# A change to a kernel

A Trainium2 kernel in Tile. Each change is traced through the code before it is run; then its result is given, and at the end why.

## The inputs

From the reference program:

~~~python
D_MODEL = 1024
BATCH = 1
SEQ = 2048
DEPTH = 1
CHUNK = 64
N_META = 16
Q_BLOCK = 128
D_MIX = D_MODEL
D_POOL = D_MIX // 2
POOL_WINDOWS = (2, 4, 8, 16)
N_POOL_GROUPS = len(POOL_WINDOWS)
POOL_GROUP = D_POOL // N_POOL_GROUPS
N_HEADS = 4
QK_NOPE = 128
QK_ROPE = 64
V_HEAD = 128
D_ATTN = N_HEADS * V_HEAD
Q_LORA = 256
KV_LORA = 128
ROPE_THETA = 10000.0
EPS = 1e-6
SPLIT_POINTS = (D_POOL, 2 * D_POOL, 2 * D_POOL + Q_LORA,
                2 * D_POOL + Q_LORA + KV_LORA,
                2 * D_POOL + Q_LORA + KV_LORA + QK_ROPE)
D_IN = 2 * D_POOL + Q_LORA + KV_LORA + QK_ROPE + D_ATTN
kernel_name = "hymba_pool_mla_hybrid"
_drawn_inputs = setup_inputs
def setup_inputs(seed: int = 0) -> dict:
    key = jax.random.key(seed)
    ks = jax.random.split(key, 16)
    f32 = jnp.float32
    def nrm(k, shape, scale):
        return jax.random.normal(k, shape, f32) * scale
    return {
        "x": nrm(ks[0], (BATCH, SEQ, D_MODEL), 1.0),
        "meta_tokens": nrm(ks[1], (N_META, D_MODEL), 1.0),
        "norm_g": 1.0 + nrm(ks[2], (DEPTH, D_MODEL), 0.02),
        "w_in": nrm(ks[3], (DEPTH, D_MODEL, D_IN), D_MODEL ** -0.5),
        "q_norm_g": 1.0 + nrm(ks[4], (DEPTH, Q_LORA), 0.02),
        "w_q_b": nrm(ks[5], (DEPTH, Q_LORA, N_HEADS * (QK_NOPE + QK_ROPE)), Q_LORA ** -0.5),
        "kv_norm_g": 1.0 + nrm(ks[6], (DEPTH, KV_LORA), 0.02),
        "w_kv_b": nrm(ks[7], (DEPTH, KV_LORA, N_HEADS * (QK_NOPE + V_HEAD)), KV_LORA ** -0.5),
        "pool_w": nrm(ks[8], (DEPTH, N_POOL_GROUPS, POOL_GROUP, POOL_GROUP), POOL_GROUP ** -0.5),
        "pool_scale": 1.0 + nrm(ks[9], (DEPTH, D_POOL), 0.02),
        "w_out": nrm(ks[10], (DEPTH, D_MIX, D_MODEL), D_MIX ** -0.5),
        "final_norm_g": 1.0 + nrm(ks[11], (D_MODEL,), 0.02),
    }
def setup_inputs(seed=0):
    import zlib
    import numpy as np
    out = dict(_drawn_inputs(seed))
    spreads = {}
    factors = {'meta_tokens': 5.875,
     'norm_g': 5.569,
     'q_norm_g': 8.0,
     'kv_norm_g': 8.0,
     'pool_scale': 8.0,
     'final_norm_g': 2.827}
    for name, (base, spread) in spreads.items():
        noise = np.random.default_rng([zlib.crc32(name.encode()), seed]).standard_normal(out[name].shape)
        drawn = base * np.exp(spread * noise) if base else spread * noise
        out[name] = __import__('jax').numpy.asarray(drawn.astype(out[name].dtype))
    for name, factor in factors.items():
        out[name] = (out[name] * factor).astype(out[name].dtype)
    return out
~~~

## The kernel

This version passes the check below.

~~~python
from contextlib import ExitStack
import numpy as np
import concourse.bass as bass
import concourse.tile as tile
from concourse import mybir
from concourse.masks import make_identity
F32 = mybir.dt.float32
F32R = mybir.dt.float32r
F16 = mybir.dt.float16
AF = mybir.ActivationFunctionType
ALU = mybir.AluOpType
AX = mybir.AxisListType
P = 128
D = 1024
SEQ = 2048
META = 16
L = SEQ + META
H = 4
CH = 64
NCH = SEQ // CH
KT = D // P
NJ = (L + P - 1) // P
G = 256
NG = SEQ // G
EPS = 1e-6
ALPHA = float(192.0 ** -0.5)
WINDOWS = (2, 4, 8, 16)
SP = float(2.0 ** 14)
SV = float(2.0 ** 8)
UNSCALE = float(2.0 ** -23)
KLO = 1024
A_ROWS = (0, 1, 1, 1, 1, 1, 1, 1, 1, 1, 1, 1, 1)
A_BUFS = (2, 2, 4)
A_LAG = (2, 0)
B1_BUFS = (2, 2, 4)
B1_LAG = (3, 1)
B2_BUFS = (2, 2, 4)
B2_LAG = (3, 1)
NS = 6
HL_PIECE = 512
QB = "m"
HOIST = 2
XAT = 1
WDVE = (10, 0, 0)
STRICT = 0
WPIECE = 256
ORDER = (5, 6, 7, 4)
QG0 = 14
QP = 3
QP2 = 15
C1W = 2
C1_AT = 12
def f(ap):
    return ap.bitcast(F32)
def hymba(tc, hT, hcat, tab, w_tok, w_m, w_out, wqT, wqr, wkT, wv, pool_w,
          gains, gkv, gfin, out):
    nc = tc.nc
    es = ExitStack()
    PSUM = bass.MemoryType.PSUM
    def open_pool(name, bufs=1, side=None, space=None):
        kw = dict(name=name, bufs=bufs)
        if not space:
            kw["reuse_waits"] = "tile"
        if side:
            kw["side"] = side
        if space:
            kw["space"] = space
        cm = tc.tile_pool(**kw)
        return cm, cm.__enter__()
    def close_pool(cm):
        cm.__exit__(None, None, None)
    ps_cm, psp = open_pool("psp", space=PSUM)
    def bank(tag, name):
        return psp.tile([P, 512], F32, name=name, tag=tag, bufs=NS if tag == "s" else 8 - NS)
    dr_cm, drp = open_pool("drp", space=bass.MemoryType.DRAM)
    const_cm, cp = open_pool("const", side="left")
    ident = cp.tile([P, P], F32, name="ident")
    make_identity(nc, ident)
    expo = cp.tile([P, 2], F32, name="expo")
    nc.gpsimd.memset(expo, -0.5)
    inv2 = cp.tile([P, 2], F32, name="inv2")
    nc.gpsimd.memset(inv2[:, 0:1], 1.0 / 256.0)
    nc.gpsimd.memset(inv2[:, 1:2], 1.0 / 128.0)
    gains_t = cp.tile([P, KT + 2 + 1 + H], F32, name="gains_t")
    nc.scalar.dma_start(out=gains_t, in_=gains)
    gin_t, gq_t, gkv_t, psc_t = gains_t[:, 0:8], gains_t[:, 8:10], gains_t[:, 10:11], gains_t[:, 11:15]
    warm = cp.tile([P, 1], F32, name="warm")
    nc.scalar.activation(out=warm, in_=expo[:, 0:1], func=AF.Exp)
    psh_t = cp.tile([P, H], F32, name="psh_t")
    nc.vector.tensor_scalar(out=psh_t, in0=psc_t, scalar1=0.5, scalar2=None, op0=ALU.mult)
    rall = cp.tile([P, 18], F32, name="rall")
    nc.gpsimd.memset(rall, 1.0)
    ca_cm, cap = open_pool("ca", side="left")
    kv_cm, kv = open_pool("kv", side="left")
    klo = kv.tile([P, 2, 2, KLO + META], F32R, name="klo")
    kx_cm, kx = open_pool("kx", side="right")
    khi = kx.tile([P, 2, 2, L - KLO], F32R, name="khi", tag="khi", bufs=1, padded_shape=[P, 2, 2, 1088])
    vh = kv.tile([P, NJ, P], F16, name="vh")
    vl = kv.tile([P, NJ, P], F16, name="vl")
    nc.gpsimd.memset(vh[:, NJ - 1, :], 0.0)
    nc.gpsimd.memset(vl[:, NJ - 1, :], 0.0)
    weh = kv.tile([P, 2, H, P], F32R, name="weh")
    wel = kv.tile([P, 2, H, P], F32R, name="wel")
    wrh = kv.tile([P, 2, G], F32R, name="wrh")
    wrl = kv.tile([P, 2, G], F32R, name="wrl")
    wvh = kv.tile([P, H, P], F32R, name="wvh")
    wvl = kv.tile([P, H, P], F32R, name="wvl")
    gqa = kv.tile([P, 2], F32, name="gqa")
    gks = kv.tile([P, 1], F32, name="gks")
    q_cm, qp = open_pool("qp", side="left")
    a_cm, ap = open_pool("ph0", side="right")
    s_cm, at = open_pool("attA", side="right")
    xb = {}
    def load_tile(j, parts=1):
        c0 = j * P
        T = min(P, L - c0)
        raw = ap.tile([P, KT, P], F32, name=f"raw{j}", tag="raw", bufs=2)
        xb[j] = (T, raw)
        kk = KT // parts
        for k in range(0, KT, kk):
            nc.sync.dma_start(out=raw[:, k:k + kk, :T], in_=hT[:, k:k + kk, c0:c0 + T])
            yield
    def load_rest(j):
        c0 = j * P
        T, raw = xb[j]
        xt = ap.tile([P, D], F32, name=f"xt{j}", tag="xt", bufs=2)
        nc.sync.dma_start(out=xt[:T], in_=hcat[c0:c0 + T, :])
        tb = ap.tile([P, 2, 64], F32, name=f"tb{j}", tag="tb", bufs=3)
        nc.sync.dma_start(out=tb[:T], in_=tab[c0:c0 + T].rearrange("t (a b) -> t a b", a=2))
        xb[j] = (T, raw, xt, tb)
    wth = ap.tile([P, KT, 448], F32R, name="wth")
    wtl = ap.tile([P, KT, 448], F32R, name="wtl")
    first = [load_tile(0, 4), load_tile(1, 4)]
    for k in range(0, KT, 2):
        wpool, wtag, wbufs = ((ap, "xt", 2), (qp, "oh", 1), (ap, "xt", 2), (qp, "ol", 1))[k // 2]
        wraw = wpool.tile([P, 2, 448], F32, name=f"wraw{k}", tag=wtag, bufs=wbufs, padded_shape=[P, 2, 512])
        if k == 0:
            nc.sync.dma_start(out=wraw[:, 0], in_=w_tok[:, 0])
            for x in first:
                next(x)
            nc.sync.dma_start(out=wraw[:, 1], in_=w_tok[:, 1])
        else:
            nc.sync.dma_start(out=wraw, in_=w_tok[:, k:k + 2])
            for x in first:
                next(x)
        for e in range(2):
            nc.scalar.mul(out=wth[:, k + e], in_=wraw[:, e], mul=gin_t[:, k + e:k + e + 1])
            nc.vector.scalar_tensor_tensor(out=wtl[:, k + e], in0=wraw[:, e], scalar=gin_t[:, k + e:k + e + 1],
                                           in1=f(wth[:, k + e]), op0=ALU.mult, op1=ALU.subtract)
    load_rest(0)
    load_rest(1)
    cq = {}
    def cq_parts(t0, n):
        parts = []
        t = max(t0, META)
        while t < t0 + n:
            r = t - META
            s = r // 512
            e = min(t0 + n, META + (s + 1) * 512)
            if s not in cq:
                cq[s] = cap.tile([P, 2, 512], F32, name=f"cq{s}", tag="ca", bufs=5)
            parts.append((s, r - s * 512, t - t0, e - t))
            t = e
        return parts
    p0 = {}
    def phase0(js):
        for j in js:
            p0[j] = (ap.tile([P, KT, P], F32R, name=f"xh{j}", tag="xh", bufs=2),
                     ap.tile([P, KT, P], F32R, name=f"xl{j}", tag="xl", bufs=2),
                     bank("s", f"tok{j}"))
        kk = 8 // len(js) // len(js)
        for k in range(0, KT, kk):
            for j in js:
                T, raw = xb[j][:2]
                xh, xl, ps = p0[j]
                nc.scalar.copy(out=xh[:, k:k + kk, :T], in_=raw[:, k:k + kk, :T])
                nc.vector.tensor_sub(out=xl[:, k:k + kk, :T], in0=raw[:, k:k + kk, :T], in1=f(xh[:, k:k + kk, :T]))
        for k in range(KT):
            for j in js:
                T = xb[j][0]
                xh, xl, ps = p0[j]
                for i, (a, w) in enumerate(((xh, wth), (xh, wtl), (xl, wth))):
                    nc.tensor.matmul(ps[:T, :448], lhsT=a[:, k, :T], rhs=w[:, k], start=k + i == 0, stop=k == KT - 1 and i == 2)
    def post0(j):
        T, raw, xt, tb = xb.pop(j)
        ps = p0.pop(j)[2]
        r = rall[:T, j:j + 1]
        ss = ap.tile([P, 1], F32, name=f"ss{j}", tag="ss", bufs=3)
        nc.scalar.activation(out=xt[:T], in_=xt[:T], func=AF.Square, accum_out=ss[:T])
        nc.gpsimd.tensor_scalar(out=ss[:T], in0=ss[:T], scalar1=1.0 / D, scalar2=EPS, op0=ALU.mult, op1=ALU.add)
        nc.gpsimd.tensor_tensor(out=r, in0=ss[:T], in1=expo[:T, 0:1], op=ALU.pow)
        s2 = ap.tile([P, 256], F32, name=f"s2{j}", tag="s2", bufs=1)
        st = ap.tile([P, 2], F32, name=f"st{j}", tag="st", bufs=3)
        nc.scalar.activation(out=s2[:T], in_=ps[:T, 0:256], func=AF.Square, scale=r, accum_out=st[:T, 0:1])
        nc.scalar.activation(out=s2[:T, :P], in_=ps[:T, 256:384], func=AF.Square, scale=r, accum_out=st[:T, 1:2])
        nc.gpsimd.tensor_tensor(out=st[:T], in0=st[:T], in1=inv2[:T], op=ALU.mult)
        nc.gpsimd.tensor_scalar(out=st[:T], in0=st[:T], scalar1=EPS, scalar2=None, op0=ALU.add)
        nc.gpsimd.tensor_tensor(out=st[:T], in0=st[:T], in1=expo[:T], op=ALU.pow)
        nc.gpsimd.tensor_scalar(out=st[:T], in0=st[:T], scalar1=r, scalar2=1.0, op0=ALU.mult, op1=ALU.mult)
        u = ap.tile([P, 512], F32, name=f"u{j}", tag="u", bufs=2)
        ra = ap.tile([P, 2, 64], F32, name=f"ra{j}", tag="ra", bufs=2)
        kr = ps[:T, 384:448]
        nc.vector.scalar_tensor_tensor(out=ra[:T, 0], in0=kr, scalar=r, in1=tb[:T, 0], op0=ALU.mult, op1=ALU.mult)
        nc.vector.scalar_tensor_tensor(out=ra[:T, 1, 0:32], in0=ps[:T, 416:448], scalar=r, in1=tb[:T, 1, 0:32], op0=ALU.mult, op1=ALU.mult)
        nc.vector.scalar_tensor_tensor(out=ra[:T, 1, 32:64], in0=ps[:T, 384:416], scalar=r, in1=tb[:T, 1, 32:64], op0=ALU.mult, op1=ALU.mult)
        nc.gpsimd.tensor_tensor(out=u[:T, 384:512].rearrange("p (a b) -> p a b", a=2),
                                in0=ra[:T, 0:1].broadcast_to([T, 2, 64]), in1=ra[:T, 1:2].broadcast_to([T, 2, 64]), op=ALU.add)
        nc.vector.tensor_scalar(out=u[:T, 0:256], in0=ps[:T, 0:256], scalar1=st[:T, 0:1], scalar2=None, op0=ALU.mult)
        nc.vector.tensor_scalar(out=u[:T, 256:384], in0=ps[:T, 256:384], scalar1=st[:T, 1:2], scalar2=None, op0=ALU.mult)
        nc.scalar.mul(out=vh[:T, j], in_=u[:T, 256:384], mul=SV)
        nc.vector.scalar_tensor_tensor(out=vl[:T, j], in0=u[:T, 256:384], scalar=SV, in1=vh[:T, j], op0=ALU.mult, op1=ALU.subtract)
        pt = bank("s", f"pt{j}").rearrange("p (a b) -> p a b", a=4)
        for a in range(4):
            nc.tensor.transpose(out=pt[:, a, :T], in_=u[:T, a * P:(a + 1) * P], identity=ident[:T, :T])
        c0 = j * P
        for (s, r0, o2, n2) in cq_parts(c0, T):
            nc.vector.tensor_copy(out=cq[s][:, :, r0:r0 + n2], in_=pt[:, 0:2, o2:o2 + n2])
        for t, b0, b1 in ((klo, 0, KLO + META), (khi, KLO, L)):
            lo, hi = max(c0, b0), min(c0 + T, b1)
            if lo < hi:
                dst, src = t[:, :, :, lo - b0:hi - b0], pt[:, 2:4, lo - c0:hi - c0]
                nc.scalar.copy(out=dst[:, 0], in_=src)
                nc.vector.tensor_sub(out=dst[:, 1], in0=src, in1=f(dst[:, 0]))
    def prep_attention():
        gk_bc = ap.tile([P, P], F32, name="gk_bc", tag="u", bufs=2, padded_shape=[P, 512])
        nc.scalar.dma_start(out=gk_bc, in_=gkv.partition_broadcast(P))
        wk_r = ap.tile([P, H, P], F32, name="wk_r", tag="u", bufs=2)
        nc.scalar.dma_start(out=wk_r, in_=wkT.rearrange("p (h c) -> p h c", h=H))
        wq_r = ap.tile([P, H, 256], F32, name="wq_r", tag="xt", bufs=2)
        nc.scalar.dma_start(out=wq_r, in_=wqT.rearrange("p (h i) -> p h i", h=H))
        wr_r = ap.tile([P, 2, 256], F32, name="wr_r", tag="raw", bufs=2, padded_shape=[P, 2, 512])
        nc.scalar.dma_start(out=wr_r, in_=wqr)
        wv_r = ap.tile([P, H, P], F32, name="wv_r", tag="raw", bufs=2, padded_shape=[P, KT, P])
        nc.scalar.dma_start(out=wv_r, in_=wv.rearrange("p (h d) -> p h d", h=H))
        nc.vector.tensor_scalar(out=gqa, in0=gq_t, scalar1=ALPHA, scalar2=None, op0=ALU.mult)
        nc.vector.tensor_scalar(out=gks, in0=gkv_t, scalar1=UNSCALE, scalar2=None, op0=ALU.mult)
        nc.vector.tensor_tensor(out=wk_r, in0=wk_r, in1=gk_bc.rearrange("p (o c) -> p o c", o=1).broadcast_to([P, H, P]), op=ALU.mult)
        for i in range(2):
            pw = bank("m", f"we{i}").rearrange("p (h c) -> p h c", h=H)
            for h in range(H):
                nc.tensor.matmul(pw[:, h], lhsT=wq_r[:, h, i * P:(i + 1) * P], rhs=wk_r[:, h], start=True, stop=True)
            nc.scalar.mul(out=weh[:, i], in_=pw, mul=gqa[:, i:i + 1])
            nc.vector.scalar_tensor_tensor(out=wel[:, i], in0=pw, scalar=gqa[:, i:i + 1], in1=f(weh[:, i]), op0=ALU.mult, op1=ALU.subtract)
            nc.scalar.mul(out=wrh[:, i], in_=wr_r[:, i], mul=gqa[:, i:i + 1])
            nc.vector.scalar_tensor_tensor(out=wrl[:, i], in0=wr_r[:, i], scalar=gqa[:, i:i + 1], in1=f(wrh[:, i]), op0=ALU.mult, op1=ALU.subtract)
        nc.scalar.mul(out=wvh, in_=wv_r, mul=gks[:, 0:1])
        nc.vector.scalar_tensor_tensor(out=wvl, in0=wv_r, scalar=gks[:, 0:1], in1=f(wvh), op0=ALU.mult, op1=ALU.subtract)
    qs = {}
    def qprep(g):
        c, o = cq[g // 2], (g % 2) * G
        ch = qp.tile([P, 2, G], F32R, name=f"ch{g}", tag="ch", bufs=1)
        cl = qp.tile([P, 2, G], F32R, name=f"cl{g}", tag="cl", bufs=1)
        nc.scalar.copy(out=ch, in_=c[:, :, o:o + G])
        nc.vector.tensor_sub(out=cl, in0=c[:, :, o:o + G], in1=f(ch))
        qh = qp.tile([P, 4, H, CH], F32R, name=f"qh{g}", tag="qh", bufs=2)
        ql = qp.tile([P, 4, H, CH], F32R, name=f"ql{g}", tag="ql", bufs=2)
        qr = qp.tile([P, 4, H, CH], F32R, name=f"qr{g}", tag="qr", bufs=2)
        for hp in range(2):
            ps = bank(QB, f"qa{g}_{hp}").rearrange("p (h c t) -> p h c t", h=2, c=4)
            for h2 in range(2):
                h = 2 * hp + h2
                i = 0
                for k in range(2):
                    for (w, x) in ((weh, ch), (wel, ch), (weh, cl)):
                        nc.tensor.matmul(ps[:, h2].rearrange("p c t -> p (c t)"), lhsT=w[:, k, h], rhs=x[:, k], start=i == 0, stop=i == 5)
                        i += 1
            dst = qh[:, :, 2 * hp:2 * hp + 2].rearrange("p c h t -> p h c t")
            nc.scalar.copy(out=dst, in_=ps)
            nc.vector.tensor_sub(out=ql[:, :, 2 * hp:2 * hp + 2].rearrange("p c h t -> p h c t"), in0=ps, in1=f(dst))
        tb = qp.tile([P, 2, 2, 64], F32, name=f"qtb{g}", tag="qtb", bufs=2)
        nc.sync.dma_start(out=tb, in_=tab[META + g * G:META + (g + 1) * G].rearrange("(s t) (a b) -> t s a b", s=2, a=2))
        ps = bank(QB, f"qp{g}")
        for s in range(2):
            i = 0
            for k in range(2):
                for (x, w) in ((ch, wrh), (ch, wrl), (cl, wrh)):
                    nc.tensor.matmul(ps[:, s * 256:(s + 1) * 256], lhsT=x[:, k, s * P:(s + 1) * P], rhs=w[:, k], start=i == 0, stop=i == 5)
                    i += 1
        p5 = ps.rearrange("p (s h d) -> p s h d", s=2, h=H)
        ra = qp.tile([P, 2, H, 64], F32, name=f"qra{g}", tag="ch", bufs=1)
        rb = qp.tile([P, 2, H, 64], F32, name=f"qrb{g}", tag="cl", bufs=1)
        for s in range(2):
            p4, cos, sin = p5[:, s], tb[:, s, 0:1], tb[:, s, 1:2]
            nc.vector.tensor_tensor(out=ra[:, s], in0=p4, in1=cos.broadcast_to([P, H, 64]), op=ALU.mult)
            nc.vector.tensor_tensor(out=rb[:, s, :, 0:32], in0=p4[:, :, 32:64], in1=sin[:, :, 0:32].broadcast_to([P, H, 32]), op=ALU.mult)
            nc.vector.tensor_tensor(out=rb[:, s, :, 32:64], in0=p4[:, :, 0:32], in1=sin[:, :, 32:64].broadcast_to([P, H, 32]), op=ALU.mult)
            nc.gpsimd.tensor_tensor(out=ra[:, s], in0=ra[:, s], in1=rb[:, s], op=ALU.add)
        pt = bank(QB, f"qt{g}").rearrange("p (s j c t) -> p s j c t", s=2, j=2, c=2)
        for s in range(2):
            for j in range(2):
                nc.tensor.transpose(out=pt[:, s, j].rearrange("p c t -> p (c t)"), in_=ra[:, s, 2 * j:2 * j + 2].rearrange("p a b -> p (a b)"), identity=ident)
        for s in range(2):
            for e in range(2):
                dst = qr[:, 2 * s:2 * s + 2, e::2].rearrange("p c h t -> p h c t")
                src = pt[e * 64:(e + 1) * 64, s]
                nc.scalar.copy(out=dst[0:64], in_=src)
                nc.vector.tensor_sub(out=dst[64:128], in0=src, in1=f(dst[0:64]))
        qs[g] = (qh, ql, qr)
    pts = {}
    seen = []
    lastq = [None]
    def scores(c, p, pool, bufs):
        qh, ql, qr = qs[c // 4]
        cc = c % 4
        n = META + CH * (c + 1)
        npad = (n + P - 1) // P * P
        nmax = META + CH * (bufs[0] + 1)
        ntm = (nmax + P - 1) // P
        blocks = []
        for t, b0, b1 in ((klo, 0, n),) if n <= KLO + META else ((klo, 0, KLO), (khi, KLO, n)):
            m = b1 - b0
            nb = (m + 511) // 512
            per = (m // 16 + nb - 1) // nb * 16
            blocks += [(o + b0, min(per, m - o), t, o) for o in range(0, m, per)]
        nb = len(blocks)
        st = qp.tile([P, 16], F32, name=f"st{c}_{p}", tag="st", bufs=6)
        mx, sm = st[:, 0:nb], st[:, 5:5 + nb]
        nm, tot, rs, ri = st[:, 10:11], st[:, 11:12], st[:, 12:13], st[:, 13:14]
        def q(t, rows=P):
            return t[:rows, cc, 2 * p:2 * p + 2].rearrange("p h t -> p (h t)")
        pss = []
        for bi, (o, w, kt, ko) in enumerate(blocks):
            ps = bank("s", f"s{c}_{p}_{bi}")
            sl = slice(ko, ko + w)
            nc.tensor.matmul(ps[:, :w], lhsT=q(qh), rhs=kt[:, 0, 0, sl], start=True, stop=False)
            nc.tensor.matmul(ps[:, :w], lhsT=q(qh), rhs=kt[:, 1, 0, sl], start=False, stop=False)
            nc.tensor.matmul(ps[:, :w], lhsT=q(ql), rhs=kt[:, 0, 0, sl], start=False, stop=False)
            nc.tensor.matmul(ps[:, :w], lhsT=q(qr), rhs=kt[:, 0, 1, sl], start=False, stop=False)
            lastq[0] = nc.tensor.matmul(ps[:, :w], lhsT=q(qr, 64), rhs=kt[:64, 1, 1, sl], start=False, stop=True)
            if nb > 1:
                nc.vector.reduce_max(out=mx[:, bi:bi + 1], in_=ps[:, :w], axis=AX.X)
            else:
                nc.vector.reduce_max(out=nm, in_=ps[:, :w], axis=AX.X, negate=True)
            pss.append(ps)
        if nb > 1:
            nc.vector.reduce_max(out=nm, in_=mx, axis=AX.X, negate=True)
        def get_pt():
            return pool.tile([P, 2 * npad // P, P], F16, name=f"pt{c}_{p}", tag="pt", bufs=bufs[3], padded_shape=[P, 2 * ntm, P])
        def get_hl():
            return pool.tile([P, 2 * npad], F16, name=f"hl{c}_{p}", tag="hl", bufs=bufs[2], padded_shape=[P, 2 * ntm * P])
        pre = None
        if pool not in seen:
            seen.append(pool)
            pre = (get_pt(), get_hl())
        pr = pool.tile([P, n], F32, name=f"p{c}_{p}", tag="p", bufs=bufs[1], padded_shape=[P, nmax])
        for bi, (o, w, _, _) in enumerate(blocks):
            nc.scalar.activation(out=pr[:, o:o + w], in_=pss[bi][:, :w], func=AF.Exp, bias=nm, accum_out=sm[:, bi:bi + 1])
        if nb > 1:
            nc.vector.reduce_sum(out=tot, in_=sm, axis=AX.X)
        else:
            tot = sm
        nc.vector.reciprocal(out=ri, in_=tot)
        nc.vector.tensor_scalar(out=rs, in0=ri, scalar1=SP, scalar2=None, op0=ALU.mult)
        def finish():
            hf = pre[1] if pre else get_hl()
            hl = hf.rearrange("p (a n) -> p a n", a=2)
            if npad > n:
                nc.gpsimd.memset(hl[:, :, n:], 0.0)
            np_ = max(1, round(n / HL_PIECE))
            step_ = (n // 16 + np_ - 1) // np_ * 16
            for o in range(0, n, step_):
                e = min(n, o + step_)
                nc.gpsimd.tensor_scalar(out=hl[:, 0, o:e], in0=pr[:, o:e], scalar1=ri, scalar2=SP, op0=ALU.mult, op1=ALU.mult)
                nc.vector.scalar_tensor_tensor(out=hl[:, 1, o:e], in0=pr[:, o:e], scalar=rs, in1=hl[:, 0, o:e], op0=ALU.mult, op1=ALU.subtract)
            pt = pre[0] if pre else get_pt()
            nc.sync.dma_start_transpose(out=pt, in_=hf)
            pts[(c, p)] = (pt, npad // P)
        return finish
    og = {}
    attn = {}
    def pv(c, p):
        g = c // 4
        if g not in og:
            og[g] = [qp.tile([P, H, 4, CH], F32R, name=f"oh{g}", tag="oh", bufs=1),
                     qp.tile([P, H, 4, CH], F32R, name=f"ol{g}", tag="ol", bufs=1), 0]
        oh, ol, _ = og[g]
        ps = bank("m", f"o{c}_{p}")
        pt, nt = pts.pop((c, p))
        i = 0
        for t in range(nt):
            for (v, a) in ((vh, 0), (vh, nt), (vl, 0)):
                nc.tensor.matmul(ps[:, :P], lhsT=v[:, t], rhs=pt[:, a + t], start=i == 0, stop=i == 3 * nt - 1)
                i += 1
        src = ps[:, :P].rearrange("p (h t) -> p h t", h=2)
        hs = slice(2 * p, 2 * p + 2)
        nc.scalar.copy(out=oh[:, hs, c % 4], in_=src)
        nc.vector.tensor_sub(out=ol[:, hs, c % 4], in0=src, in1=f(oh[:, hs, c % 4]))
        og[g][2] += 1
        if og[g][2] == 8:
            vproj(g)
    cab = []
    def vproj(g):
        oh, ol, _ = og.pop(g)
        pool = cab[0] if g >= 5 else cap
        t = pool.tile([P, H, G], F32, name=f"at{g}", tag="ca", bufs=3 if g >= 5 else 5)
        for hp in range(2):
            ps = bank("m", f"av{g}_{hp}")
            for h2 in range(2):
                h = 2 * hp + h2
                for i, (w, x) in enumerate(((wvh, oh), (wvl, oh), (wvh, ol))):
                    nc.tensor.matmul(ps[:, h2 * G:(h2 + 1) * G], lhsT=w[:, h], rhs=x[:, h].rearrange("p c t -> p (c t)"), start=i == 0, stop=i == 2)
            nc.scalar.copy(out=t[:, 2 * hp:2 * hp + 2].rearrange("p h t -> p (h t)"), in_=ps)
        attn[g] = t
    pend = []
    fin = []
    def step(c, p, pool, bufs, lag, delay):
        fin.append(scores(c, p, pool, bufs))
        while len(fin) > delay:
            fin.pop(0)()
        pend.append((c, p))
        while len(pend) > lag:
            if STRICT:
                with tc.issue_after(lastq[0].ins):
                    pv(*pend.pop(0))
            else:
                pv(*pend.pop(0))
    def flush():
        while fin:
            fin.pop(0)()
        while pend:
            pv(*pend.pop(0))
    SUBS = [(0, 272)] + [(272 + 256 * i, 256) for i in range(7)]
    MORDER = (0, 4, 1, 5, 2, 6, 3, 7, 8, 9, 10, 11)
    PASSES = ((0,), (1, 2, 3), (4, 5, 6, 7))
    cpools = []
    cnt = {"x": 0, "wr": 0, "wh": 0, "wl": 0}
    xs, wts, mixg, rbcs = {}, {}, {}, {}
    def wtile(tag, cols, dt, name):
        n = cnt[tag]
        cnt[tag] += 1
        pool = cpools[0 if len(cpools) == 1 or n % 4 < 2 else 1]
        return pool.tile([P, cols], dt, name=name, tag=tag, bufs=2, padded_shape=[P, 1088 if tag == "wr" else D])
    def xtile(name):
        n = cnt["x"]
        cnt["x"] += 1
        if n % 4 == 0:
            t = kx.tile([P, 2, 2176], F32R, name=name, tag="khi", bufs=1)[:, :, :2048 + (128 if n == 0 else 0)]
        else:
            t = cpools[1].tile([P, 2, 2048], F32R, name=name, tag=f"y{n % 4}", bufs=1)
        return t[:, 0], t[:, 1]
    def load_x(i):
        o, n = SUBS[i]
        h_, l_ = xtile(f"y{i}")
        xh = h_[:, :KT * n].rearrange("p (k t) -> p k t", k=KT)
        xl = l_[:, :KT * n].rearrange("p (k t) -> p k t", k=KT)
        for k0 in (0, 4):
            raw = wtile("wr", 4 * n, F32, f"yr{i}_{k0}").rearrange("p (k t) -> p k t", k=4)
            nc.sync.dma_start(out=raw, in_=hT[:, k0:k0 + 4, o:o + n])
            for k in range(k0, k0 + 4):
                nc.scalar.mul(out=xh[:, k], in_=raw[:, k - k0], mul=gin_t[:, k:k + 1])
                nc.vector.scalar_tensor_tensor(out=xl[:, k], in0=raw[:, k - k0], scalar=gin_t[:, k:k + 1], in1=f(xh[:, k]),
                                               op0=ALU.mult, op1=ALU.subtract)
        xs[i] = (xh, xl)
        pool, b = (cpools[0], 1) if i == 0 else (cpools[1], 4)
        rbcs[i] = pool.tile([P, n], F32, name=f"rbc{i}", tag="rbc", bufs=b)
        nc.scalar.dma_start(out=rbcs[i], in_=rd[o:o + n].partition_broadcast(P))
    def load_w(ps_, m):
        wr = wtile("wr", D, F32, f"wr{ps_}_{m}")
        nc.sync.dma_start(out=wr, in_=w_m[m])
        wh = wtile("wh", D, F32R, f"wh{ps_}_{m}")
        wl = wtile("wl", D, F32R, f"wl{ps_}_{m}")
        for n, o in enumerate(range(0, D, WPIECE)):
            sl = slice(o, o + WPIECE)
            nc.scalar.copy(out=wh[:, sl], in_=wr[:, sl])
            eng = nc.vector if WDVE[ps_] >> n & 1 else nc.gpsimd
            eng.tensor_tensor(out=wl[:, sl], in0=wr[:, sl], in1=f(wh[:, sl]), op=ALU.subtract)
        wts[(ps_, m)] = (wh.rearrange("p (k c) -> p k c", k=KT), wl.rearrange("p (k c) -> p k c", k=KT))
    def mproj(ps_, m, i):
        o, n = SUBS[i]
        sk = n - G if m >= 4 else 0
        wh, wl = wts[(ps_, m)]
        xh, xl = xs[i]
        ps = bank("s", f"mp{i}_{m}")
        e = 0
        for k in range(KT):
            for (a, x) in ((wh, xh), (wl, xh), (wh, xl)):
                nc.tensor.matmul(ps[:, :n - sk], lhsT=a[:, k], rhs=x[:, k, sk:n], start=e == 0, stop=e == 3 * KT - 1)
                e += 1
        return ps
    def pool_in(g, i, ps):
        n = SUBS[i][1]
        c1, carry = cw["pool"], cw["carry"]
        u = c1.tile([P, 16 + n], F32, name=f"u{i}_{g}", tag="u", bufs=2, padded_shape=[P, 288])
        nc.gpsimd.tensor_copy(out=u[:, 0:16], in_=carry[:, g])
        nc.vector.tensor_tensor(out=u[:, 16:16 + n], in0=ps[:, :n], in1=rbcs[i], op=ALU.mult)
        nc.gpsimd.tensor_copy(out=carry[:, g], in_=u[:, n:n + 16])
        src, lo, stp = u, 0, 1
        for q in range(g + 1):
            lo += stp
            dst = c1.tile([P, 16 + n], F32, name=f"w{i}_{g}_{q}", tag="win", bufs=2, padded_shape=[P, 288])
            nc.vector.tensor_add(out=dst[:, lo:16 + n], in0=src[:, lo:16 + n], in1=src[:, lo - stp:16 + n - stp])
            src = dst
            stp *= 2
        t0 = 16 + n - G
        pl = c1.tile([P, G], F32, name=f"pl{i}_{g}", tag="th", bufs=2)
        nc.vector.scalar_tensor_tensor(out=pl, in0=src[:, t0:16 + n], scalar=1.0 / WINDOWS[g], in1=u[:, t0:16 + n],
                                       op0=ALU.mult, op1=ALU.subtract)
        plh = c1.tile([P, G], F32R, name=f"plh{i}_{g}", tag="plh", bufs=2)
        pll = c1.tile([P, G], F32R, name=f"pll{i}_{g}", tag="pll", bufs=1)
        nc.scalar.copy(out=plh, in_=pl)
        nc.vector.tensor_sub(out=pll, in0=pl, in1=f(plh))
        return plh, pll
    def gate(m, i, ps):
        n = SUBS[i][1]
        gt = cw["pool"].tile([P, G], F32, name=f"gt{i}_{m}", tag="gt", bufs=3)
        th = cw["pool"].tile([P, G], F32, name=f"th{i}_{m}", tag="th", bufs=2)
        nc.vector.tensor_tensor(out=gt, in0=ps[:, :G], in1=rbcs[i][:, n - G:n], op=ALU.mult)
        nc.scalar.activation(out=th, in_=gt, func=AF.Tanh, scale=0.5)
        nc.vector.scalar_tensor_tensor(out=gt, in0=th, scalar=1.0, in1=gt, op0=ALU.add, op1=ALU.mult)
        return gt
    def pool_out(g, i, plh, pll, gt):
        pwh, pwl = cw["pw"]
        ps = bank("m", f"pm{i}_{g}")
        for e, (w, x) in enumerate(((pwh, plh), (pwl, plh), (pwh, pll))):
            nc.tensor.matmul(ps[:, :G], lhsT=w[:, g], rhs=x, start=e == 0, stop=e == 2)
        nc.vector.scalar_tensor_tensor(out=mixg[i][:, g], in0=ps[:, :G], scalar=psh_t[:, g:g + 1],
                                       in1=gt, op0=ALU.mult, op1=ALU.mult)
    cw = {}
    def pre_c(pool):
        cpools.append(pool)
        cw["pool"] = pool
        cw["carry"] = pool.tile([P, H, 16], F32, name="carry")
        nc.gpsimd.memset(cw["carry"], 0.0)
        mixg[0] = pool.tile([P, H, G], F32, name="mix0")
        load_x(0)
        load_w(0, MORDER[0])
        load_w(0, MORDER[1])
        pw_r = wtile("wr", H * P, F32, "pw_r")
        nc.sync.dma_start(out=pw_r, in_=pool_w)
        pwh = pool.tile([P, H, P], F32R, name="pwh")
        pwl = pool.tile([P, H, P], F32R, name="pwl")
        pw4 = pw_r.rearrange("p (g d) -> p g d", g=H)
        nc.scalar.copy(out=pwh, in_=pw4)
        nc.vector.tensor_sub(out=pwl, in0=pw4, in1=f(pwh))
        cw["pw"] = (pwh, pwl)
    wos = {}
    def load_wo(kp):
        woh, wol = (t.rearrange("p (k n) -> p k n", k=2) for t in xtile(f"wo{kp}"))
        for e in range(2):
            k = 2 * kp + e
            wr = wtile("wr", D, F32, f"wor{k}")
            nc.sync.dma_start(out=wr, in_=w_out[:, k])
            nc.scalar.copy(out=woh[:, e], in_=wr)
            nc.vector.tensor_sub(out=wol[:, e], in0=wr, in1=f(woh[:, e]))
            wos[k] = (woh[:, e], wol[:, e])
    delayed = []
    def run_pass(ps_):
        subs = PASSES[ps_]
        for pi in range(0, len(MORDER), 2):
            m0, m1 = MORDER[pi], MORDER[pi + 1]
            for n, i in enumerate(subs):
                if i not in xs:
                    load_x(i)
                for m in (m0, m1):
                    if (ps_, m) not in wts:
                        load_w(ps_, m)
                if n == len(subs) // 2 and pi + 2 < len(MORDER):
                    load_w(ps_, MORDER[pi + 2])
                    load_w(ps_, MORDER[pi + 3])
                q0 = mproj(ps_, m0, i)
                if m0 < 4:
                    pls = pool_in(m0, i, q0)
                else:
                    g0 = gate(m0, i, q0)
                g1 = gate(m1, i, mproj(ps_, m1, i))
                while delayed:
                    pool_out(*delayed.pop())
                if m0 < 4:
                    delayed.append((m0, i, *pls, g1))
                else:
                    t = attn[i]
                    for m, gt in ((m0, g0), (m1, g1)):
                        nc.gpsimd.tensor_tensor(out=t[:, m - 8], in0=t[:, m - 8], in1=gt, op=ALU.mult)
                if ps_ == 0 and XAT <= pi // 2 < XAT + 3:
                    load_x(1 + pi // 2 - XAT)
                if ps_ == 0 and pi == len(MORDER) - 2:
                    load_w(1, MORDER[0])
                    load_w(1, MORDER[1])
                if pi == len(MORDER) - 2:
                    if ps_ == 2:
                        load_wo(n)
                    elif ps_ == 1:
                        if n == 0:
                            load_x(4)
                            load_w(2, MORDER[0])
                            load_w(2, MORDER[1])
                        load_x(5 + n)
            del wts[(ps_, m0)], wts[(ps_, m1)]
    rows = [(c, p) for c in range(8) for p in range(2)]
    per_tile = {j: v for j, v in zip(range(4, 17), A_ROWS)}
    phase0((0, 1))
    for j in range(2, NJ):
        for _ in load_tile(j):
            pass
        phase0((j,))
        post0(j - 2)
        load_rest(j)
        if j == 2:
            prep_attention()
        if j == QG0:
            qprep(ORDER[0])
        if j == NJ - 1:
            post0(j - 1)
            post0(j)
        if j == 4:
            qprep(0)
        if j == 7:
            qprep(1)
        for _ in range(per_tile.get(j, 0)):
            step(*rows.pop(0), at, (7,) + A_BUFS, *A_LAG)
    while rows:
        step(*rows.pop(0), at, (7,) + A_BUFS, *A_LAG)
    pr0 = tc.cur_priority
    flush()
    rt = ap.tile([18, P], F32, name="rt", tag="u", bufs=2, padded_shape=[18, 512])
    prt = bank("m", "prt")
    nc.tensor.transpose(out=prt[:18, :P], in_=rall, identity=ident)
    nc.scalar.copy(out=rt, in_=prt[:18, :P])
    rd = drp.tile([18 * P], F32, name="rd")
    nc.scalar.dma_start(out=rd.rearrange("(a b) -> a b", b=P), in_=rt)
    close_pool(s_cm)
    close_pool(a_cm)
    cb_cm, cbp = open_pool("cab", side="right")
    cab.append(cbp)
    s_cm, at = open_pool("attB", side="right")
    order = ORDER
    for gi, g in enumerate(order):
        for c in range(4 * g + 3, 4 * g - 1, -1):
            if c % 4 == QP:
                qprep(order[gi + 1] if gi + 1 < 4 else 3)
            for p in range(2):
                if gi == 0 and c % 4 == 3 and p < HOIST:
                    with tc.high_priority(offset=tc.cur_priority - pr0):
                        step(c, p, at, (NCH - 1,) + B1_BUFS, *B1_LAG)
                else:
                    step(c, p, at, (NCH - 1,) + B1_BUFS, *B1_LAG)
    if QP2 == 15:
        qprep(2)
    for p in range(2):
        step(15, p, at, (NCH - 1,) + B1_BUFS, *B1_LAG)
    flush()
    close_pool(s_cm)
    c1_cm, c1 = open_pool("c1", side="right")
    s_cm, at = open_pool("attC", side="right")
    for c in range(14, 7, -1):
        if c == QP2:
            qprep(2)
        for p in range(2):
            step(c, p, at, (14,) + B2_BUFS, *B2_LAG)
        if c == C1_AT:
            pre_c(c1)
    flush()
    close_pool(s_cm)
    close_pool(q_cm)
    close_pool(kv_cm)
    mx_cm, mxp = open_pool("mixp", side="left")
    for i in range(1, NG):
        mixg[i] = mxp.tile([P, H, G], F32, name=f"mix{i}")
    gf = mxp.tile([P, D], F32, name="gf")
    c2_cm, c2 = open_pool("c2", side="right")
    cpools.append(c2)
    run_pass(0)
    run_pass(1)
    run_pass(2)
    nc.scalar.dma_start(out=gf, in_=gfin.partition_broadcast(P))
    for t in range(SEQ // P):
        xr = wtile("wr", D, F32, f"xr{t}")
        nc.sync.dma_start(out=xr, in_=hcat[META + t * P:META + (t + 1) * P, :])
        mh = wtile("wh", D, F32R, f"mh{t}").rearrange("p (k t) -> p k t", k=KT)
        ml = wtile("wl", D, F32R, f"ml{t}").rearrange("p (k t) -> p k t", k=KT)
        a = attn[t // 2][:, :, (t % 2) * P:(t % 2 + 1) * P]
        m = mixg[t // 2][:, :, (t % 2) * P:(t % 2 + 1) * P]
        nc.scalar.copy(out=mh[:, 0:4], in_=m)
        nc.scalar.copy(out=mh[:, 4:8], in_=a)
        nc.gpsimd.tensor_tensor(out=ml[:, 0:4], in0=m, in1=f(mh[:, 0:4]), op=ALU.subtract)
        nc.vector.tensor_sub(out=ml[:, 4:8], in0=a, in1=f(mh[:, 4:8]))
        ss = c2.tile([P, 4], F32, name=f"oss{t}", tag="oss", bufs=3)
        for hf in range(2):
            ps = bank("s", f"op{t}_{hf}")
            sl = slice(hf * 512, hf * 512 + 512)
            i = 0
            for k in range(KT):
                wh, wl = wos[k]
                for (x, w) in ((mh, wh), (mh, wl), (ml, wh)):
                    nc.tensor.matmul(ps, lhsT=x[:, k], rhs=w[:, sl], start=i == 0, stop=i == 3 * KT - 1)
                    i += 1
            nc.vector.tensor_add(out=xr[:, sl], in0=ps, in1=xr[:, sl])
            sq = mxp.tile([P, 512], F32, name=f"osq{t}_{hf}", tag="osq", bufs=1)
            nc.scalar.activation(out=sq, in_=xr[:, sl], func=AF.Square, accum_out=ss[:, hf:hf + 1])
        nc.gpsimd.tensor_tensor(out=ss[:, 2:3], in0=ss[:, 0:1], in1=ss[:, 1:2], op=ALU.add)
        nc.gpsimd.tensor_scalar(out=ss[:, 2:3], in0=ss[:, 2:3], scalar1=1.0 / D, scalar2=EPS, op0=ALU.mult, op1=ALU.add)
        nc.gpsimd.tensor_tensor(out=ss[:, 3:4], in0=ss[:, 2:3], in1=expo[:, 0:1], op=ALU.pow)
        nc.vector.scalar_tensor_tensor(out=xr, in0=xr, scalar=ss[:, 3:4], in1=gf, op0=ALU.mult, op1=ALU.mult)
        nc.sync.dma_start(out=out[t * P:(t + 1) * P, :], in_=xr)
    close_pool(c2_cm)
    close_pool(c1_cm)
    close_pool(cb_cm)
    close_pool(kx_cm)
    close_pool(mx_cm)
    close_pool(ca_cm)
    close_pool(const_cm)
    close_pool(dr_cm)
    close_pool(ps_cm)
def rope_constants():
    a = np.arange(32, dtype=np.float32) / np.float32(32)
    inv = np.float32(1.0) / (10000.0 ** a.astype(np.float64)).astype(np.float32)
    ang = (np.arange(L, dtype=np.float32)[:, None] * inv[None, :]).astype(np.float64)
    c, s = np.cos(ang).astype(np.float32), np.sin(ang).astype(np.float32)
    return np.ascontiguousarray(np.concatenate([c, c, -s, s], axis=1))
def layout(x, meta_tokens, norm_g, w_in, q_norm_g, w_q_b, kv_norm_g, w_kv_b,
           pool_w, pool_scale, w_out, final_norm_g):
    A = lambda v: np.ascontiguousarray(np.asarray(v))
    x, meta_tokens = A(x), A(meta_tokens)
    hcat = A(np.concatenate([meta_tokens, x[0]], axis=0))
    w_in = A(w_in)[0]
    wq = A(w_q_b)[0].reshape(256, H, 192)
    wkv = A(w_kv_b)[0].reshape(128, H, 256)
    wm = np.concatenate([w_in[:, :1024], w_in[:, 1472:1984]], axis=1)
    return {
        "hT": A(hcat.T.reshape(KT, P, L).transpose(1, 0, 2)),
        "hcat": hcat,
        "tab": rope_constants(),
        "w_tok": A(w_in[:, 1024:1472].reshape(KT, P, 448).transpose(1, 0, 2)),
        "w_m": A(wm.reshape(KT, P, 12, P).transpose(2, 1, 0, 3).reshape(12, P, D)),
        "w_out": A(A(w_out)[0].reshape(KT, P, D).transpose(1, 0, 2)),
        "wqT": A(wq[:, :, :128].transpose(2, 1, 0).reshape(P, H * 256)),
        "wqr": A(wq[:, :, 128:].reshape(2, P, 256).transpose(1, 0, 2)),
        "wkT": A(wkv[:, :, :128].transpose(2, 1, 0).reshape(P, H * P)),
        "wv": A(wkv[:, :, 128:].reshape(P, H * P)),
        "pool_w": A(A(pool_w)[0].transpose(1, 0, 2).reshape(P, H * P)),
        "gains": A(np.concatenate([A(norm_g)[0].reshape(KT, P).T, A(q_norm_g)[0].reshape(2, P).T,
                                   A(kv_norm_g)[0].reshape(1, P).T, A(pool_scale)[0].reshape(H, P).T], axis=1)),
        "gkv": A(A(kv_norm_g)[0]),
        "gfin": A(final_norm_g),
    }
def kernel(x, meta_tokens, norm_g, w_in, q_norm_g, w_q_b, kv_norm_g, w_kv_b,
           pool_w, pool_scale, w_out, final_norm_g):
    import concourse.bacc as bacc
    from concourse.bass_utils import run_bass_kernel_spmd
    arrays = layout(x, meta_tokens, norm_g, w_in, q_norm_g, w_q_b, kv_norm_g, w_kv_b,
                    pool_w, pool_scale, w_out, final_norm_g)
    nc = bacc.Bacc("TRN2", target_bir_lowering=False, num_devices=1)
    args = [nc.dram_tensor(f"{k}_in", v.shape, mybir.dt.from_np(v.dtype), kind="ExternalInput").ap()
            for k, v in arrays.items()]
    out = nc.dram_tensor("out_dram", (SEQ, D), F32, kind="ExternalOutput").ap()
    with tile.TileContext(nc, schedule_with_timeline_sim=True) as tc:
        hymba(tc, *args, out)
    r = run_bass_kernel_spmd(nc, [{f"{k}_in": v for k, v in arrays.items()}], core_ids=[0])
    return r.results[0]["out_dram"].reshape(1, SEQ, D)
~~~

## The check

Each version is built for the chip and then run in the instruction-level simulator with its race detector on. The run must end, and the outputs must be finite and agree with the reference within bounds. A version can fail by a data race, a semaphore race, a deadlock, NaN or inf, wrong values, a read of memory that it has not written, or a refusal by the build. The simulator fills memory that was never written with NaN and refuses most reads of bytes that still belong to an earlier tile. Tile gives a tile its slot at its first write; tiles of one tag take their slots in the order in which the code first writes them, while other ready work may be reordered; a deadlock over slots is found when the kernel is built. The race detector takes semaphore waits and drains, with what follows from them, as order. Queue order serves between TensorE's matmuls and transposes, except in the row-tile case below; on another engine it does not order a compute instruction's write after an earlier compute instruction's read, whatever the distance. It also counts as data races, when nothing orders them, two engines on one PSUM bank and 32-partition quadrant, reads included; two matmuls from different row tiles of one tiling mode into one bank and quadrant; and two Pool instructions in which different Q7 cores both read or both write the same 16 partitions, the cores being counted from each operand's start partition. A wait on an engine's compute instruction covers its earlier compute instructions. Most reads of SBUF or PSUM bytes last written under another tensor's name are refused, padding included.

## Change 1, to the kernel above

~~~diff
--- before.py
+++ after.py
@@ -25,9 +25,10 @@
 EPS = 1e-6
 ALPHA = float(192.0 ** -0.5)
 WINDOWS = (2, 4, 8, 16)
-SP = float(2.0 ** 14)
 SV = float(2.0 ** 8)
-UNSCALE = float(2.0 ** -23)
+UNSCALE = float(2.0 ** -9)
+LNP = float(14.0 * np.log(2.0))
+LPOOL = (0, 1, 0, 1, 0)
 KLO = 1024
 A_ROWS = (0, 1, 1, 1, 1, 1, 1, 1, 1, 1, 1, 1, 1)
 A_BUFS = (2, 2, 4)
@@ -37,7 +38,6 @@
 B2_BUFS = (2, 2, 4)
 B2_LAG = (3, 1)
 NS = 6
-HL_PIECE = 512
 QB = "m"
 HOIST = 2
 XAT = 1
@@ -297,6 +297,23 @@
                 nc.vector.tensor_sub(out=dst[64:128], in0=src, in1=f(dst[0:64]))
         qs[g] = (qh, ql, qr)
     pts = {}
+    rsum = {}
+    rbs = {}
+    def recips(g):
+        rs = rsum.pop(g)[0]
+        ri = qp.tile([P, 8], F32, name=f"ri{g}", tag="ri", bufs=2)
+        nc.vector.reciprocal(out=ri, in_=rs.rearrange("p c a -> p (c a)"))
+        ps = bank("m", f"rt{g}")
+        nc.tensor.transpose(out=ps[:8, :P], in_=ri, identity=ident)
+        rt = qp.tile([8, P], F32, name=f"rt{g}", tag="rt", bufs=1)
+        nc.scalar.copy(out=rt, in_=ps[:8, :P])
+        rd_ = drp.tile([8, 2, CH], F32, name=f"rd{g}")
+        nc.scalar.dma_start(out=rd_.rearrange("a h t -> a (h t)"), in_=rt)
+        rb = [qp.tile([P, 2, 4, CH], F32, name=f"rb{g}_{p}", tag=("ch", "cl")[p], bufs=1) for p in range(2)]
+        for p in range(2):
+            for h in range(2):
+                nc.scalar.dma_start(out=rb[p][:, h], in_=rd_.rearrange("(c a) h t -> a h c t", a=2)[p, h].partition_broadcast(P))
+        rbs[g] = rb
     seen = []
     lastq = [None]
     def scores(c, p, pool, bufs):
@@ -315,7 +332,11 @@
         nb = len(blocks)
         st = qp.tile([P, 16], F32, name=f"st{c}_{p}", tag="st", bufs=6)
         mx, sm = st[:, 0:nb], st[:, 5:5 + nb]
-        nm, tot, rs, ri = st[:, 10:11], st[:, 11:12], st[:, 12:13], st[:, 13:14]
+        nm, nb_ = st[:, 10:11], st[:, 11:12]
+        g = c // 4
+        if g not in rsum:
+            rsum[g] = [qp.tile([P, 4, 2], F32, name=f"rs{g}", tag="rs", bufs=2), 0]
+        tot = rsum[g][0][:, cc, p:p + 1]
         def q(t, rows=P):
             return t[:rows, cc, 2 * p:2 * p + 2].rearrange("p h t -> p (h t)")
         pss = []
@@ -342,26 +363,27 @@
         if pool not in seen:
             seen.append(pool)
             pre = (get_pt(), get_hl())
+        nc.vector.tensor_scalar(out=nb_, in0=nm, scalar1=LNP, scalar2=None, op0=ALU.add)
         pr = pool.tile([P, n], F32, name=f"p{c}_{p}", tag="p", bufs=bufs[1], padded_shape=[P, nmax])
+        hf = pre[1] if pre else get_hl()
+        hl = hf.rearrange("p (a n) -> p a n", a=2)
+        if npad > n:
+            nc.gpsimd.memset(hl[:, :, n:], 0.0)
         for bi, (o, w, _, _) in enumerate(blocks):
-            nc.scalar.activation(out=pr[:, o:o + w], in_=pss[bi][:, :w], func=AF.Exp, bias=nm, accum_out=sm[:, bi:bi + 1])
+            sl = slice(o, o + w)
+            nc.scalar.activation(out=pr[:, sl], in_=pss[bi][:, :w], func=AF.Exp, bias=nb_,
+                                 accum_out=sm[:, bi:bi + 1] if nb > 1 else tot)
         if nb > 1:
             nc.vector.reduce_sum(out=tot, in_=sm, axis=AX.X)
-        else:
-            tot = sm
-        nc.vector.reciprocal(out=ri, in_=tot)
-        nc.vector.tensor_scalar(out=rs, in0=ri, scalar1=SP, scalar2=None, op0=ALU.mult)
+        for bi, (o, w, _, _) in enumerate(blocks):
+            sl = slice(o, o + w)
+            nc.scalar.copy(out=hl[:, 0, sl], in_=pr[:, sl])
+            eng = nc.gpsimd if LPOOL[bi] else nc.vector
+            eng.tensor_tensor(out=hl[:, 1, sl], in0=pr[:, sl], in1=hl[:, 0, sl], op=ALU.subtract)
+        rsum[g][1] += 1
+        if rsum[g][1] == 8:
+            recips(g)
         def finish():
-            hf = pre[1] if pre else get_hl()
-            hl = hf.rearrange("p (a n) -> p a n", a=2)
-            if npad > n:
-                nc.gpsimd.memset(hl[:, :, n:], 0.0)
-            np_ = max(1, round(n / HL_PIECE))
-            step_ = (n // 16 + np_ - 1) // np_ * 16
-            for o in range(0, n, step_):
-                e = min(n, o + step_)
-                nc.gpsimd.tensor_scalar(out=hl[:, 0, o:e], in0=pr[:, o:e], scalar1=ri, scalar2=SP, op0=ALU.mult, op1=ALU.mult)
-                nc.vector.scalar_tensor_tensor(out=hl[:, 1, o:e], in0=pr[:, o:e], scalar=rs, in1=hl[:, 0, o:e], op0=ALU.mult, op1=ALU.subtract)
             pt = pre[0] if pre else get_pt()
             nc.sync.dma_start_transpose(out=pt, in_=hf)
             pts[(c, p)] = (pt, npad // P)
@@ -399,7 +421,8 @@
                 h = 2 * hp + h2
                 for i, (w, x) in enumerate(((wvh, oh), (wvl, oh), (wvh, ol))):
                     nc.tensor.matmul(ps[:, h2 * G:(h2 + 1) * G], lhsT=w[:, h], rhs=x[:, h].rearrange("p c t -> p (c t)"), start=i == 0, stop=i == 2)
-            nc.scalar.copy(out=t[:, 2 * hp:2 * hp + 2].rearrange("p h t -> p (h t)"), in_=ps)
+            nc.vector.tensor_tensor(out=t[:, 2 * hp:2 * hp + 2].rearrange("p h t -> p (h t)"), in0=ps,
+                                    in1=rbs[g][hp].rearrange("p h c t -> p (h c t)"), op=ALU.mult)
         attn[g] = t
     pend = []
     fin = []
~~~

### Trace

1. The diff in order.
 - Constants: `SP` goes, `UNSCALE` becomes 2^-9, `LNP` and `LPOOL` arrive, `HL_PIECE` goes.
 - New `recips(g)`: qp tags `ri` (2), `rt` (1), a PSUM bank of tag `m`, a DRAM tile, and two tiles `rb` in qp tags `ch` and `cl` (1 buffer each).
 - `scores`: a group tile `rs` (tag `rs`, 2), `nb_` in column 11 of `st`, `tot` inside `rs`.
 - `scores`: the exponent is biased by `nb_`; hl is now written in `scores`, split between ScalarE and GpSimd or VectorE; the eighth row of a group calls `recips`.
 - `finish` keeps only the transpose DMA.
 - `vproj`: the ScalarE copy becomes a VectorE multiply of the bank by `rbs[g][hp]`.

2. Scale. Does 2^-9 fit? Formerly probabilities carried 2^14 and V carried `SV` = 2^8, and 2^-23 left 2^-1 for the gate's doubled form. Now `pr` is exp(s - max) * 2^14, its sum carries 2^14 too, and the reciprocal of that sum cancels it. What remains is 2^8 from V, so 2^-9 again leaves 2^-1. The largest value is 16384, which fp16 holds. The scale agrees.

3. Layout of the reciprocals. `rs` is `[P, 4, 2]` with partition (h t) and free (c a). Transposed, row c*2+a holds (h t), and `rd_` is `[8, 2, 64]`. `rearrange("(c a) h t -> a h c t")[p, h]` gives [c, t], broadcast into `rb[p][:, h]` of shape `[P, 4, 64]`. In `vproj`, bank columns are h2*256 + c*64 + t; `rb` flattened as (h c t) matches. All eight columns are written before the reciprocal: `tot` is column (cc, p), each (c, p) of the group contributes one, and `recips` runs at count 8.

4. Operands. The VectorE multiply reads one PSUM operand and one SBUF operand. GpSimd sees only `pr` and `hl`, both SBUF. `LPOOL` has 5 entries; for n = 2064 the blocks are 1024 in two and 1040 in three, so the last index is 4. The transpose input `ri` is `[128, 8]` into `ps[:8, :128]`. The DRAM round trip is tracked as a tile of `drp`, like the existing `rd`.

5. hl moved into `scores`. Blocks cover 0..n and the memset covers n..npad in both halves, so the transpose reads only written bytes. The delay of phase B now keeps one more hl alive, against 4 buffers. `get_hl` before `finish` and the pt order: hl of row r is first written in row r's `scores` and freed by its transpose, queued at most one row later. With 4 buffers that closes.

6. New space: `rs` 2 x 32 B, `ri` 2 x 32 B, `rt` 512 B, before padding; `rb` is 2 x 4 x 64 x 4 = 2048 B, exactly the `ch` and `cl` tile size. Growth is small, and the whole total is not formed here.

7. Tags `ch` and `cl` with one buffer: when does a `rb` tile leave its slot? Its last reader is
 `in1=rbs[g][hp].rearrange("p h c t -> p (h c t)")` in `vproj(g)`, which runs from `pv` once `og[g][2] == 8`. The other users of the two tags are in `qprep`: `ch`/`cl` and then `qra`/`qrb`. So any `qprep` written between `recips(g)` and `vproj(g)` has to wait for `vproj(g)`.

8. Phase A by hand. `A_ROWS` gives 0 rows at j = 4 and one each for j = 5..16. Row r is issued at j = 5 + r.
 - j = 4: `qprep(0)`; j = 5: row 0 = (0,0); j = 7: `qprep(1)`, then row 2.
 - j = 12: row 7 = (3,1), the eighth row of group 0, so `recips(0)` takes the `ch` and `cl` slots for `rb0_0` and `rb0_1`.
 - `A_LAG` = (2, 0): after row 7, `pend` holds rows 6 and 7.
 - j = 13: row 8 is appended, row 6 is popped into `pv`; `pend` holds rows 7 and 8.
 - j = 14: `if j == QG0: qprep(ORDER[0])` comes before the step loop, so `qprep(5)` is written now. Only then does row 9 run and pop row 7, and `pv(3,1)` calls `vproj(0)`.
 Thus `ch5` is first written, in code order, after `rb0` and before `vproj(0)`.

9. Could the scheduler simply run `pv(3,1)` and `vproj(0)` ahead of `qprep(5)`? Their inputs do not depend on `qprep(5)`. Their PSUM banks do: `bank("m", f"o{c}_{p}")` and `bank("m", f"av{g}_{hp}")` share tag `m` (8 - NS = 2 buffers) with `bank(QB, f"qa{g}_{hp}")`, since `QB = "m"`. Tiles of one tag are first written in code order, so `qa5_0`, `qa5_1`, `qp5` and `qt5` precede `o3_1` and `av0_0`.

10. The cycle:
 - `ch5`'s write `nc.scalar.copy(out=ch, in_=c[:, :, o:o + G])` waits for slot `ch`, held by `rb0_0`.
 - `rb0_0` is released after `vproj(0)`'s multiply into `t`.
 - `vproj(0)` needs `oh0`/`ol0` complete, hence `pv(3,1)`, hence bank `o3_1`.
 - `o3_1` may be written only after `qa5_0`.
 - `qa5_0`'s matmuls read `ch5`.
 Nothing outside it can break the ring; another free bank would not help, because the order within the tag is what holds `o3_1` back.

11. Was it absent before? Formerly `ch` and `cl` were held only inside a `qprep`: `ra`, the last user, is freed by that `qprep`'s own transposes. The tenure across later rows is new.

12. Later places repeat it. In phase B, lag 3 leaves three rows of group g in `pend` when the next group's first chunk calls `qprep` (c % 4 == 3), again before `vproj(g)`. For instance `recips(5)` precedes `qprep(7)`, while `vproj(5)` comes three steps into group 6.

13. Weighing. Arithmetic, layout and coverage of hl hold. The slot cycle at j = 14 is fixed by program order and tag order, not by timing, so it should appear while the build allocates slots, ahead of any simulated value or race. The forecast is a deadlock over `ch`/`cl` and tag `m`.

Verdict before the run: it deadlocks (chance of passing: 4 in 100).

### Result

The version deadlocked.

~~~text
DeadlockException: Deadlock detected!
Tile qtb7_2760 (needed by I-2761, InstDMACopy from kernel.py::271) is waiting for a slot of tag 'qtb' of pool 'qp' (bufs=2); all of that tag's slots are held by qtb5_1533, qtb6_2137.
Tile ch5_1496 (needed by I-1498, InstTensorCopy from kernel.py::253) is waiting for a slot of tag 'ch' of pool 'qp' (bufs=1); all of that tag's slots are held by rb0_0_1317.
Tile hl6_1_1909 (needed by I-1910, InstMemset from kernel.py::371) is waiting for a slot of tag 'hl' of pool 'attA' (bufs=2); all of that tag's slots are held by hl5_1_1848, hl6_0_1877.
Tile pt5_1_1853 (needed by I-1854, InstDmaTransposeAnt from kernel.py::388) is waiting for a slot of tag 'pt' of pool 'attA' (bufs=4); all of that tag's slots are held by pt3_1_1323, pt4_0_1415, pt4_1_1586, pt5_0_1697.
Tile p7_1_1992 (needed by I-1995, InstActivation from kernel.py::374) is waiting for a slot of tag 'p' of pool 'attA' (bufs=2); all of that tag's slots are held by p6_1_1908, p7_0_1948.
If the tiles on a line above must be live at the same time, raise bufs= for their tag or give some of them another tag.
  line 769, in kernel: with tile.TileContext(nc, schedule_with_timeline_sim=True) as tc:
~~~

## Trying a fix

Steps 7 to 10 found this fault. The message's `ch5_1496` waits for the one buffer of tag `ch`, held by `rb0_0_1317`; `qtb7`, `hl6_1`, `pt5_1` and `p7_1` are queues behind it. A repair must take `rb` only after the group's last `pv`.

~~~diff
--- before.py
+++ after.py
@@ -381,7 +381,4 @@
             eng = nc.gpsimd if LPOOL[bi] else nc.vector
             eng.tensor_tensor(out=hl[:, 1, sl], in0=pr[:, sl], in1=hl[:, 0, sl], op=ALU.subtract)
-        rsum[g][1] += 1
-        if rsum[g][1] == 8:
-            recips(g)
         def finish():
             pt = pre[0] if pre else get_pt()
@@ -414,4 +411,5 @@
     def vproj(g):
         oh, ol, _ = og.pop(g)
+        recips(g)
         pool = cab[0] if g >= 5 else cap
         t = pool.tile([P, H, G], F32, name=f"at{g}", tag="ca", bufs=3 if g >= 5 else 5)
~~~

With `recips(g)` inside `vproj(g)`, no `qprep` stands between the writes of `rb` and its last read, in any phase. All eight sums exist by then, and two `rs` buffers cover a lag of three rows. `hl` has 2 buffers, enough for a delay of one. No space is added; `rb` under its own tags would have cost 4096 B. The change's own 640 B leave about 480 B beside `c1` and `attC`, the main risk, with values untested. Chance of passing: 77 in 100.

The patched version passed the check.

The pass confirms the slots, the values and the space. The patched version was not run on a chip. It cures the fault and keeps the change; the reciprocals and their DRAM round trip are now written in the code after the group's last `pv`. "A repair must take `rb` only after the group's last `pv`" is too strong: separate tags would also break the ring, given the space. `vproj` serves all groups, so no other place needs mending.

## Why change 1 failed

The check states the rule that decides the case: tiles of one tag are first written in code order, so a holder of a single buffer may not need, for its release, a tile that comes later in another tag than a tile that depends on the waiting one. Before the change both tags went only to tiles written and last read inside one `qprep`, so no holder waited for a later row's `pv`. That tag `m` closes the ring is read off the code, since the message names no bank.

On a chip. The build stops while the instructions are being ordered, so no program exists and nothing reaches a chip.

The trace in hindsight. Steps 8 to 10 decided it. Step 5 is false: "against 4 buffers" and "With 4 buffers that closes"; `bufs[2]` is 2 in all three phases, and the message prints `hl` with bufs=2; 4 is the count for `pt`. Two still suffice for a delay of 1, since the transpose of row r is written before row r + 2 writes its `hl`. The repeats in step 12 follow from the printed order, though the message lists only one stuck `ch` tile; the patched version has none of them. Its pass also supports the scale and layout of steps 2 and 3 in the simulator, and shows that the space left open in step 6 suffices.

To carry over. When a new tile borrows a single-buffer tag, list in code order every other writer of that tag between its first write and its last read, counting the pipeline lag. Then check whether that last reader, or anything that feeds it, needs a tile of another tag that comes after one in such a writer's chain. With more buffers the same holds once all of them are taken.
